# A change to a kernel

A Trainium2 kernel in Tile for eight cores. Each change is traced through the code before it is run; then its result is given, and at the end why.

## The inputs

From the reference program:

~~~python
D_MODEL = 1024
BATCH = 1
SEQ = 512
DEPTH = 2
HEAD_DIM = 64
NA_HEADS = 8
DIFF_HEADS = 4
GQA_Q_HEADS = 8
GQA_KV_HEADS = 2
BRANCH_WIDTH = 512
N_BRANCHES = 3
D_FF = 2816
GRID_W = 64
NA_WIN_ROWS = 8
NA_WIN_COLS = 16
WINDOW = 128
BLOCK = 128
T5_BUCKETS = 32
T5_MAX_DIST = 128
T5_HEADS = DIFF_HEADS + GQA_Q_HEADS
NEG_INF = -1e30
EPS = 1e-6
PROJ_SPLITS = (
    NA_HEADS * HEAD_DIM, NA_HEADS * HEAD_DIM, NA_HEADS * HEAD_DIM,
    DIFF_HEADS * 2 * HEAD_DIM, DIFF_HEADS * 2 * HEAD_DIM, DIFF_HEADS * 2 * HEAD_DIM,
    GQA_Q_HEADS * HEAD_DIM, GQA_KV_HEADS * HEAD_DIM, GQA_KV_HEADS * HEAD_DIM,
)
W_IN_COLS = sum(PROJ_SPLITS)
PROJ_OFFSETS = tuple(sum(PROJ_SPLITS[:i + 1]) for i in range(len(PROJ_SPLITS) - 1))
kernel_name = "hybrid_parallel_gated_encoder"
_drawn_inputs = setup_float32
def setup_float32(seed: int = 0) -> dict:
    key = jax.random.key(0)
    ks = jax.random.split(key, 16)
    def nrm(k, shape, scale):
        return jax.random.normal(k, shape, jnp.float32) * scale
    return {
        "x": nrm(ks[0], (BATCH, SEQ, D_MODEL), 1.0),
        "w_in": nrm(ks[1], (DEPTH, D_MODEL, W_IN_COLS), D_MODEL ** -0.5),
        "w_branch": nrm(ks[2], (DEPTH, N_BRANCHES, BRANCH_WIDTH, D_MODEL), BRANCH_WIDTH ** -0.5),
        "w_gate": nrm(ks[3], (DEPTH, D_MODEL, N_BRANCHES * D_MODEL), D_MODEL ** -0.5),
        "b_gate": nrm(ks[4], (DEPTH, N_BRANCHES * D_MODEL), 0.02),
        "w_o": nrm(ks[5], (DEPTH, D_MODEL, D_MODEL), D_MODEL ** -0.5),
        "norm_g": 1.0 + nrm(ks[6], (DEPTH, 3, D_MODEL), 0.02),
        "final_g": 1.0 + nrm(ks[7], (D_MODEL,), 0.02),
        "ffn_w_gate": nrm(ks[8], (DEPTH, 2, D_MODEL, D_FF), D_MODEL ** -0.5),
        "ffn_w_up": nrm(ks[9], (DEPTH, 2, D_MODEL, D_FF), D_MODEL ** -0.5),
        "ffn_w_down": nrm(ks[10], (DEPTH, 2, D_FF, D_MODEL), D_FF ** -0.5),
        "na_rpb": nrm(ks[11], (DEPTH, NA_HEADS, 2 * NA_WIN_ROWS - 1, 2 * NA_WIN_COLS - 1), 0.1),
        "diff_lambda": nrm(ks[12], (DEPTH, 4, HEAD_DIM), 0.1),
        "diff_subln_g": 1.0 + nrm(ks[13], (DEPTH, 2 * HEAD_DIM), 0.02),
        "gqa_sink": nrm(ks[14], (DEPTH, GQA_Q_HEADS), 0.5),
        "rel_bias_table": nrm(ks[15], (T5_BUCKETS, T5_HEADS), 0.1),
    }
def setup_float32(seed=0):
    import zlib
    import numpy as np
    out = dict(_drawn_inputs(seed))
    spreads = {}
    factors = {'b_gate': 8.0,
     'final_g': 2.855,
     'na_rpb': 6.242,
     'diff_lambda': 2.699,
     'diff_subln_g': 4.578,
     'gqa_sink': 8.0}
    for name, (base, spread) in spreads.items():
        noise = np.random.default_rng([zlib.crc32(name.encode()), seed]).standard_normal(out[name].shape)
        drawn = base * np.exp(spread * noise) if base else spread * noise
        out[name] = __import__('jax').numpy.asarray(drawn.astype(out[name].dtype))
    for name, factor in factors.items():
        out[name] = (out[name] * factor).astype(out[name].dtype)
    return out
def setup_inputs():
    return {k: jnp.asarray(v).astype(jnp.bfloat16) for k, v in setup_float32(0).items()}
~~~

## The kernel

This version passes the check below. Parts that the changes do not touch are left out, as marked.

~~~python
import math
import ml_dtypes
import numpy as np
from concourse import bass, mybir
BF = mybir.dt.bfloat16
F32 = mybir.dt.float32
ALU = mybir.AluOpType
ACT = mybir.ActivationFunctionType
GROUPS = [list(range(8))]
EPS = 1e-6
HT = 256
NEG = -1e30
# ... lines 13 to 47 left out
def kernel(tc, ins, outs):
    nc = tc.nc
    v, sc, gp, te, sy = nc.vector, nc.scalar, nc.gpsimd, nc.tensor, nc.sync
# ... lines 51 to 65 left out
    ):
        def psum(dtype=F32, n=512):
            return pp.tile([128, n], dtype, tag="ps", name="ps")
        def bc_cols(ap, n):
            return ap.unsqueeze(1).broadcast_to([ap.shape[0], n, ap.shape[1]])
        xa = [sp.tile([128, 2, 1024], BF, tag=f"got{s}", bufs=1, name="xa") for s in range(2)]
        def load_x(s):
            for b in range(2):
                t0 = s * HT + b * 128
                sy.dma_start(out=xa[s][:, b, :], in_=ins["x"][0, t0 : t0 + 128, :])
        load_x(0)
        ident = kp.tile([128, 128], BF, name="ident")
        sc.dma_start(out=ident[:], in_=d_ident[:, :])
        grow = kp.tile([8, 128], BF, name="grow")
        sc.dma_start(out=grow[:], in_=ins["norm_g"][0, 0].rearrange("(k p) -> k p", p=128))
        onehot = kp.tile([33, 1024], BF, name="onehot")
        sc.dma_start(out=onehot[:], in_=d_onehot[:, :])
        namask = kp.tile([128, 64], BF, name="namask")
        sc.dma_start(out=namask[:], in_=d_namask[:, :])
# ... lines 85 to 116 left out
        gfr = kp.tile([128, 128], BF, name="gfr")
# ... lines 118 to 145 left out
        def load_attn(l, part):
            if part == 0:
                win[l] = wp.tile([128, 8, 768], BF, tag="win", name=f"win{l}")
            w, src = win[l], ins["w_in"][l]
# ... lines 150 to 191 left out
        ones = kp.tile([128, 128], BF, name="ones")
# ... lines 193 to 195 left out
        ps = psum()
        for _ in range(8):
# ... lines 198 to 200 left out
        mhalf = kp.tile([128, 2], F32, name="mhalf")
# ... lines 202 to 213 left out
        def own_x():
            v.tensor_copy(identf[:], ident[:])
            ps = psum(BF, 1024)
            te.transpose(ps[:, 0:7], graw[:], ident[0:7, 0:7])
            v.tensor_copy(g32[:], ps[:, 0:7])
            v.tensor_scalar(hg32[:], g32[:], 0.5, None, ALU.mult)
            pt = psum(BF, 1024)
            for b in range(4):
                te.transpose(pt[:, b * 128 : (b + 1) * 128], xin[:, b, :], ident[:])
            for s in range(2):
                sc.copy(xres[s][:], pt[:, s * HT : (s + 1) * HT])
                next_xg(s, 1)
        def next_xg(s, gi):
            t = sp.tile([128, HT], F32, tag=f"xgo{s}", bufs=1, name="xgo")
            v.tensor_scalar(t[:], xres[s][:], g32[:, gi : gi + 1], None, ALU.mult)
            xgo[s] = t
        gk = kp.tile([128, 8], F32, name="gk")
        def first_g():
            ps = psum(BF, 1024)
            te.transpose(ps[:, 0:8], grow[:], ident[0:8, 0:8])
            v.tensor_copy(gk[:], ps[:, 0:8])
        def first(s):
            o = Half()
            def turn_x():
                o.bank = [psum(BF, 1024) for _ in range(2)]
                for k in range(8):
                    for b in range(2):
                        c0 = (k % 4) * HT + b * 128
                        te.transpose(
                            o.bank[k // 4][:, c0 : c0 + 128], xa[s][:, b, k * 128 : (k + 1) * 128], ident[:]
                        )
            def scale_x():
                o.xg = sp.tile([128, 8, HT], BF, tag=f"xg{s}", bufs=1, name="xg")
                for k in range(8):
                    src = o.bank[k // 4][:, (k % 4) * HT : (k % 4 + 1) * HT]
                    if k in (0, 1, 2, 4, 6):
                        v.tensor_scalar(o.xg[:, k, :], src, gk[:, k : k + 1], None, ALU.mult)
                    else:
                        sc.activation(o.xg[:, k, :], src, ACT.Copy, scale=gk[:, k : k + 1])
            def norm_x():
                ss = sp.tile([128, 2], F32, tag=f"rct{s}", bufs=1, name="ss")
                for b in range(2):
                    junk = sp.tile([128, 1024], BF, tag=f"yac{s}", bufs=1, name="junk")
                    sc.activation(junk[:], xa[s][:, b, :], ACT.Square, scale=1.0 / 32, accum_out=ss[:, b : b + 1])
                t = sp.tile([128, 2], F32, tag=f"rcu{s}", bufs=1, name="rcu")
# ... lines 259 to 265 stand in the diff
                replica_groups=GROUPS, shared_outs=[d for d, *_ in items], sems=len(items), stream=stream
            ) as cc:
                incs = []
                for sem, (d, s_, mode, pat) in zip(cc.sems, items):
# ... lines 270 to 288 stand in the diff
            bcasts(f"q{s}", [(o.sg[:], row[:], "repeat", "R p f -> S (R p) f")])
        def rcol(s, o):
            if hasattr(o, "rc"):
                return o.rc
            sg = o.sg
            ps = psum()
            for b in range(2):
                te.matmul(
                    ps[:, b : b + 1], lhsT=sg[:, b * 128 : (b + 1) * 128], rhs=inv[0:8, 0:1], start=True, stop=True
                )
            t = sp.tile([128, 2], F32, tag=f"rct{s}", bufs=1, name="rct")
            v.tensor_scalar(t[:], ps[:, 0:2], EPS, None, ALU.add)
            r = sp.tile([128, 2], F32, tag=f"rc{s}", name="rc")
            gp.tensor_tensor(r[:], t[:], mhalf[:, 0:2], ALU.pow)
            return r
        def rdiag(s, rc):
            dg = sp.tile([128, HT], BF, tag=f"rdg{s}", bufs=1, name="rdg")
            for b in range(2):
                v.tensor_scalar(dg[:, b * 128 : (b + 1) * 128], ident[:], rc[:, b : b + 1], None, ALU.mult)
            return dg
        def rbc(s, dg):
            ps = psum()
            te.matmul(ps[:, 0:HT], lhsT=ones[:], rhs=dg[:], start=True, stop=True)
            r = sp.tile([128, HT], F32, tag=f"r{s}", name="r")
            sc.copy(r[:], ps[:, 0:HT])
            return r
        MS = (128, 128, 96)
        def reduce_mm(got):
            ps = psum()
            for r_ in range(8):
                te.matmul(ps[:, 0:HT], lhsT=ident[:], rhs=got[:, r_, :], start=r_ == 0, stop=r_ == 7)
            return ps
        def ffn_half(s, l, i, inp, pend, first_=False, last=False):
            w, d = wgu[l, i], wd[l, i]
            banks, gus, sis, acts = {}, {}, {}, {}
            def up(j, e):
                if e == 0:
                    banks[j] = psum()
                for k in range(8):
                    te.matmul(
                        banks[j][:, e * HT : (e + 1) * HT],
                        lhsT=w[:, k, e * 352 + j * 128 : e * 352 + j * 128 + 128],
                        rhs=inp.xg[:, k, :],
# ... lines 332 to 334 left out
            def up_rest():
                banks[2] = psum()
# ... lines 337 to 346 left out
            def act_rest(rc):
                si = sp.tile([128, 2, 96], BF, tag=f"sr{s}", bufs=1, name="sr")
                t = sp.tile([128, 2, 96], BF, tag=f"tr{s}", bufs=1, name="tr")
                for b in range(2):
                    c0 = b * 192
                    sc.activation(si[:, b, :], banks[2][:, c0 : c0 + 96], ACT.Silu, scale=rc[:, b : b + 1])
                    v.scalar_tensor_tensor(
                        t[:, b, :], banks[2][:, c0 + 96 : c0 + 192], rc[:, b : b + 1], si[:, b, :], ALU.mult, ALU.mult
                    )
                return t
            def turn_rest(t):
                pt = psum(BF, 1024)
                for b in range(2):
                    te.transpose(pt[0:96, b * 128 : (b + 1) * 128], t[:, b, :], ident[:])
                a = sp.tile([128, HT], BF, tag=f"act{s}2", bufs=1, name="act")
                sc.copy(a[0:96], pt[0:96, 0:HT])
                acts[2] = a
            def gu(j):
                t = sp.tile([128, 2, HT], BF, tag=f"gu{s}", bufs=2, name="gu")
                v.tensor_tensor(t[:], banks[j][:].rearrange("p (e t) -> p e t", e=2), bc_cols(r[:], 2), ALU.mult)
                si = sp.tile([128, HT], BF, tag=f"si{s}", bufs=2, name="si")
                sc.activation(si[:], t[:, 0, :], ACT.Silu)
                gus[j], sis[j] = t, si
            def fin(j):
                a = sp.tile([128, HT], BF, tag=f"act{s}{j}", bufs=1, name="act")
                v.tensor_tensor(a[:], sis[j][:], gus[j][:, 1, :], ALU.mult)
                acts[j] = a
            if first_:
# ... lines 375 to 377 left out
                rc = rcol(s, inp)
            else:
                up_rest()
                rc = rcol(s, inp)
                up(0, 0)
                up(0, 1)
            dg = rdiag(s, rc)
            tr = act_rest(rc)
            if pend:
                pend.pre()
            r = rbc(s, dg)
            up(1, 0)
            gu(0)
            if pend:
                pend.red()
# ... lines 393 to 401 stand in the diff
                    pend.ssq()
                return last_down(d, acts)
            db = [psum() for _ in range(4)]
            first_mm = True
            for js in ((2, 0), (1,)):
                for q in range(4):
                    for e in range(2):
                        c0 = (2 * q + e) * 128
                        for j in js:
                            te.matmul(
                                db[q][:, e * HT : (e + 1) * HT],
                                lhsT=d[0 : MS[j], j, c0 : c0 + 128],
                                rhs=acts[j][0 : MS[j], :],
                                start=j == 2 and e == 0,
# ... lines 416 to 422 stand in the diff
                            pend.ssq()
            part = sp.tile([128, 8, HT], BF, tag=f"part{s}", bufs=1, name="part")
            for q in range(4):
                dst = part[:, 2 * q : 2 * q + 2, :].rearrange("p e t -> p (e t)")
                if q == 3:
                    v.tensor_copy(dst[:, 0:HT], db[q][:, 0:HT])
                    sc.copy(dst[:, HT:512], db[q][:, HT:512])
                elif q == 1:
                    v.tensor_copy(dst, db[q][:])
                else:
                    sc.copy(dst, db[q][:])
            got = sp.tile([128, 8, HT], BF, tag=f"got{s}", bufs=1, name="got")
            bcasts(f"a{s}", [(got[:], part[:], "rearrange", "R p S f -> S p R f")])
            return got
        def last_down(d, acts):
            gots = []
            for b in range(2):
                db = [psum(), psum()]
                for j in (2, 0, 1):
                    for m in range(8):
                        te.matmul(
# ... lines 444 to 450 left out
                part = sp.tile([128, 8, 128], BF, tag=f"part{b}", bufs=1, name="partb")
                sc.copy(part[:, 0:4, :].rearrange("p e t -> p (e t)"), db[0][:])
                v.tensor_copy(part[:, 4:8, :].rearrange("p e t -> p (e t)"), db[1][:])
                got = sp.tile([128, 8, 128], BF, tag=f"md{b}", bufs=1, name="gotb")
                bcasts(f"a{b}", [(got[:], part[:], "rearrange", "R p S f -> S p R f")])
                gots.append(got)
            return gots
        def own_turned():
            t = sp.tile([128, 4, 128], F32, tag="sx", bufs=4, name="xt")
            ps = psum()
            for b in range(4):
                te.transpose(
# ... lines 463 to 466 left out
        def final_tail(xt, blocks, got, ch):
            o, n = Half(), len(blocks)
            def red():
                o.ps = psum()
                for b in range(n):
                    for r_ in range(8):
                        te.matmul(
                            o.ps[:, b * 128 : (b + 1) * 128],
                            lhsT=got[:, r_, b * 128 : (b + 1) * 128],
                            rhs=ident[:],
                            start=r_ == 0,
                            stop=r_ == 7,
                        )
            def upd():
                y = sp.tile([128, n, 128], F32, tag="gr", bufs=3, name="y")
                for b, t in enumerate(blocks):
# ... lines 483 to 515 stand in the diff
            def pre():
                if got is None:
                    return
                o.t4 = sp.tile([128, 4, HT], BF, tag=f"yac{s}", bufs=1, name="t4")
                v.tensor_tensor(o.t4[:], got[:, 0:4, :], got[:, 4:8, :], ALU.add)
            def red():
                if got is None:
                    o.ps = mm()
                    return
# ... lines 525 to 535 stand in the diff
        def t5_vectors():
            for which, scr in ((0, scr_d), (1, scr_g)):
                vec = sp.tile([128, 1024], BF, tag=f"md{which}", bufs=1, name="vec")
                tb = tabs[:, which : which + 1].broadcast_to([33, 128])
                for hf in range(2):
                    ps = psum()
                    te.matmul(ps[:], lhsT=tb, rhs=onehot[:, hf * 512 : (hf + 1) * 512], start=True, stop=True)
                    sc.activation(vec[:, hf * 512 : (hf + 1) * 512], ps[:], ACT.Copy, scale=8.0)
# ... lines 544 to 554 left out
        def t5_end():
            nonlocal bdt
            bdt = kp.tile([128, 768], BF, name="bdt")
            v.tensor_scalar(bdt[:], t5w[:, 128:896], par[:, 0:1], None, ALU.mult)
            v.scalar_tensor_tensor(bdt[:], t5w[:, 0:768], par[:, 1:2], bdt[:], ALU.mult, ALU.add)
# ... lines 560 to 573 left out
        def na_end(l):
            nb = kp.tile([128, 15, 64], BF, name=f"nb{l}")
            for c0 in (0, 31, 62):
                n = min(31, 64 - c0)
                win_ = nraw[l][:, c0 : c0 + 465].rearrange("p (a b) -> p a b", b=31)[:, :, 0:n]
                v.scalar_tensor_tensor(
                    nb[:, :, c0 : c0 + n], win_, 8.0, bc_cols(namask[:, c0 : c0 + n], 15), ALU.mult, ALU.add
# ... lines 581 to 593 left out
            v.tensor_scalar(sg_[:], subg[:, l : l + 1], 1.0 - lam_init, None, ALU.mult)
            subs[l] = sg_
            h_ = kp.tile([128, 3], F32, name=f"hb{l}")
            v.tensor_scalar(h_[:], bgr[:, l, :], 0.5, None, ALU.mult)
            hb[l] = h_
            ns = kp.tile([128, 1], F32, name=f"nsink{l}")
            v.tensor_scalar(ns[:], sinkr[:, l : l + 1], -1.0, None, ALU.mult)
            nsink[l] = ns
        sx_g = [kp.tile([128, 400], F32, name=f"sxg{t}") for t in range(4)]
        def score_tile(name):
            return sp.tile([128, 512], F32, tag="sx", bufs=4, name=name)
        def ttr(ps, bias, init, out_s):
            nm = sp.tile([128, 1], F32, tag="nm", bufs=16, name="nm")
            v.tensor_tensor_reduce(
                out=out_s, in0=ps, in1=bias, scale=-0.125, scalar=init, op0=ALU.add, op1=ALU.min, accum_out=nm[:]
            )
            return nm
        def expo(out_s, n, nm, tag):
            p = sp.tile([128, 512], BF, tag="p" + tag, bufs=3, name="p")
            den = sp.tile([128, 1], F32, tag="den", bufs=12, name="den")
            sc.activation(p[:, 0:n], out_s[:, 0:n], ACT.Exp, bias=nm[:], scale=-1.0, accum_out=den[:])
            return p, den
        def diag(den, extra=None):
            ri = sp.tile([128, 1], F32, tag="ri", bufs=12, name="ri")
            v.reciprocal(ri[:], den[:])
            dg = sp.tile([128, 128], BF, tag="dg", bufs=8, name="dg")
            if extra is None:
                v.tensor_scalar(dg[:], ident[:], ri[:], None, ALU.mult)
            else:
                v.tensor_scalar(dg[:], ident[:], ri[:], extra, ALU.mult, ALU.mult)
            return dg
        def turn(p, dg, nb_, tag, eng=None):
            pt = psum()
            for kt in range(nb_):
                te.matmul(
                    pt[:, kt * 128 : (kt + 1) * 128],
                    lhsT=p[:, kt * 128 : (kt + 1) * 128],
                    rhs=dg[:],
                    start=True,
                    stop=True,
                )
            pb = sp.tile([128, 512], BF, tag="pt" + tag, bufs=3, name="pt")
            (eng or sc.copy)(pb[:, 0 : nb_ * 128], pt[:, 0 : nb_ * 128])
            return pb
        def attention(l, inp, pend, next_gi):
            w = win[l]
            kac = sp.tile([128, 512], BF, tag="kac", bufs=1, name="kac")
            kd = sp.tile([128, 512], BF, tag="kd", bufs=1, name="kd")
# ... lines 642 to 663 stand in the diff
                rs[s] = rbc(s, dg)
            def keep_kd(s):
                v.tensor_tensor(kd[:, s * HT : (s + 1) * HT], b2s[s][:, HT:512], rs[s][:], ALU.mult)
            def keep_kac(s):
                v.tensor_tensor(kac[:, s * HT : (s + 1) * HT], b1s[s][:, HT:512], rs[s][:], ALU.mult)
# ... lines 669 to 674 stand in the diff
                v.scalar_tensor_tensor(qs[s][:], q[:, 128:256], par[:, 1:2], q0[:], ALU.mult, ALU.add)
            def keep_qa(s):
                qa[s] = sp.tile([128, HT], BF, tag=f"qac{s}", bufs=1, name="qac")
                v.tensor_tensor(qa[s][:], b1s[s][:, 0:HT], rs[s][:], ALU.mult)
            bvs = {}
            def values(s, bs=(0, 1)):
                if s not in bvs:
                    bvs[s] = psum()
                bv = bvs[s]
                for b in bs:
                    for k in range(8):
                        te.matmul(
                            bv[:, b * 256 : (b + 1) * 256],
                            lhsT=inp[s].xg[:, k, b * 128 : (b + 1) * 128],
                            rhs=w[:, k, 512:768],
                            start=k == 0,
                            stop=k == 7,
                        )
                for b in bs:
                    sc.activation(
# ... lines 695 to 707 stand in the diff
                t_ = sp.tile([128, HT], F32, tag=f"tg{s}{b}", bufs=1, name="tg")
                sc.activation(t_[:], gr[:], ACT.Tanh, bias=hb[l][:, b : b + 1], scale=0.5)
                tg[s, b] = t_
            def one(out, lhsT, rhs):
                te.matmul(out, lhsT=lhsT, rhs=rhs, start=True, stop=True)
            def s_diff(out, s, c, k0, k1):
                one(out, qs[s][64 * c : 64 * c + 64, :], kd[64 * c : 64 * c + 64, k0:k1])
            def s_na(out, t, k0, k1):
                one(out, qa[t // 2][0:64, (t % 2) * 128 : (t % 2) * 128 + 128], kac[0:64, k0:k1])
            def s_gqa(out, t, k0, k1):
                one(out, qa[t // 2][64:128, (t % 2) * 128 : (t % 2) * 128 + 128], kac[64:128, k0:k1])
            def b_diff(s, k0, k1):
                return bdt[:, 256 - 256 * s + k0 : 256 - 256 * s + k1]
            def b_na(t, k0, k1):
                st = 7 - 2 * t + k0 // 64
                return nab[l][:, st : st + (k1 - k0) // 64, :].rearrange("p a b -> p (a b)")
            def b_gqa(t, k0, k1):
                o = 128 * (1 - t)
# ... lines 726 to 732 stand in the diff
                        te.matmul(
                            pt[:, kt * 128 : (kt + 1) * 128],
                            lhsT=p[:, kt * 128 : (kt + 1) * 128],
                            rhs=dg[:],
                            start=c == 0,
# ... lines 738 to 744 stand in the diff
                for kt in range(4):
                    te.matmul(
                        po[:, 0:128],
                        lhsT=ab[:, kt * 128 : (kt + 1) * 128],
                        rhs=vt[:, kt, 64:192],
# ... lines 750 to 770 stand in the diff
                te.matmul(pq[:, 0:128], lhsT=ob[:], rhs=dd[:], start=True, stop=True)
                dmsg = sp.tile([128, 128], BF, tag=f"dmsg{s}", bufs=1, name="dmsg")
                sc.activation(dmsg[:], pq[:, 0:128], ACT.Copy, scale=subs[l][:])
                yb = sp.tile([128, 8, 128], BF, tag=f"yb{s}", bufs=1, name="yb")
                bcasts(f"d{s}", [(yb[:], dmsg[:], "repeat", "R p f -> S p R f")])
                return yb
            def pv(py, half, b, pb, k0, nb_):
                r0, c0 = (0, 0) if half == 0 else (64, 192)
                for kt in range(nb_):
                    te.matmul(
                        py[r0 : r0 + 64, b * 128 : (b + 1) * 128],
                        lhsT=vt[:, k0 + kt, c0 : c0 + 64],
                        rhs=pb[:, kt * 128 : (kt + 1) * 128],
                        start=kt == 0,
                        stop=kt == nb_ - 1,
                    )
            def y_send(s, py):
                ymsg = sp.tile([128, HT], BF, tag=f"ymsg{s}", bufs=1, name="ymsg")
                sc.copy(ymsg[:], py[:, 0:HT])
                yac = sp.tile([128, 8, HT], BF, tag=f"yac{s}", bufs=1, name="yac")
                bcasts(f"y{s}", [(yac[:], ymsg[:], "repeat", "R p f -> S p R f")])
                return yac
            def branches(s, yac, yb):
                pa, pc, pb_ = psum(), psum(), psum()
                for r_ in range(8):
                    te.matmul(
                        pa[:, 0:HT], lhsT=wac[l][0:64, r_, :], rhs=yac[0:64, r_, :], start=r_ == 0, stop=r_ == 7
                    )
                    te.matmul(
                        pc[:, 0:HT], lhsT=wac[l][64:128, r_, :], rhs=yac[64:128, r_, :], start=r_ == 0, stop=r_ == 7
                    )
                for h in range(4):
                    te.matmul(
                        pb_[:, 0:HT],
                        lhsT=wbb[l][:, h, :],
                        rhs=yb[:, 2 * h : 2 * h + 2, :].rearrange("p a b -> p (a b)"),
                        start=h == 0,
                        stop=h == 3,
                    )
                ms = []
                for b, ps in ((0, pa), (2, pc), (1, pb_)):
                    m_ = sp.tile([128, HT], F32, tag=f"m{b}", name="m")
                    v.scalar_tensor_tensor(m_[:], tg[s, b][:], 1.0, ps[:, 0:HT], ALU.add, ALU.mult)
                    ms.append(m_)
                    if b == 2:
                        v.tensor_tensor(ms[0][:], ms[0][:], ms[1][:], ALU.add)
                mm = sp.tile([128, HT], BF, tag=f"mm{s}", bufs=1, name="mm")
                v.tensor_tensor(mm[:], ms[0][:], ms[2][:], ALU.add)
                md = sp.tile([128, 8, HT], BF, tag=f"md{s}", bufs=1, name="md")
                bcasts(f"m{s}", [(md[:], mm[:], "repeat", "R p f -> S p R f")])
                return md
            def out_mm(md):
                ps = psum()
                for r_ in range(8):
# ... lines 825 to 845 stand in the diff
            s_na(e1[:, 256:512], 0, 0, 256)
# ... lines 847 to 868 stand in the diff
            l1, l2, l3 = psum(), psum(), psum()
            s_diff(l1[:, 0:256], 0, 0, 256, 512)
            s_diff(l2[:, 0:256], 0, 1, 256, 512)
# ... lines 872 to 960 stand in the diff
            gate_out(1, 2)
# ... lines 962 to 968 stand in the diff
            return [t0, t1]
        def ffn(l, i, cur, pend, gi, between=None):
            got = ffn_half(0, l, i, cur[0], pend, first_=l == 0 and i == 0)
            ta = tail(0, gi, None, got)
# ... lines 973 to 975 left out
            return [ta, tail(1, gi, None, got_b)]
# ... lines 977 to 982 left out
        cur[0].red()
        cur[0].ssq()
        cur[0].upd()
# ... lines 986 to 1012 left out
        got = ffn_half(0, 1, 1, cur[0], cur[1])
        xt = own_turned()
        fa = final_tail(xt, (0, 1), got, 0)
# ... lines 1016 to 1026 stand in the diff
~~~

## The check

Each version is built for the chip and then run in the instruction-level simulator with its race detector on. The run must end, and the outputs must be finite and agree with the reference within bounds. A version can fail by a data race, a semaphore race, a deadlock, NaN or inf, wrong values, a read of memory that it has not written, or a refusal by the build. The simulator fills memory that was never written with NaN and refuses most reads of bytes that still belong to an earlier tile. Tile gives a tile its slot at its first write; tiles of one tag take their slots in the order in which the code first writes them, while other ready work may be reordered; a deadlock over slots is found when the kernel is built.

## Change 1, to the kernel above

~~~diff
--- before.py
+++ after.py
@@ -259,7 +259,8 @@
                 gp.tensor_scalar(t[:], ss[:], EPS, None, ALU.add)
                 o.rc = sp.tile([128, 2], F32, tag=f"rc{s}", name="rc")
                 gp.tensor_tensor(o.rc[:], t[:], mhalf[:, 0:2], ALU.pow)
-            o.pre, o.red, o.upd, o.ssq = lambda: None, turn_x, scale_x, norm_x
+            o.later = o.pre = o.msg = lambda: None
+            o.red, o.upd, o.ssq = turn_x, scale_x, norm_x
             return o
         def bcasts(stream, items):
             with tc.collective(
@@ -270,19 +271,19 @@
                     incs.append(cc.remote_dma_broadcast_einops(d, s_, remote_sem=sem, **{mode: pat}))
                 for sem, inc, (d, *_) in zip(cc.sems, incs, items):
                     cc.wait_inc(sem, inc, acquire=[d])
-        def add_term(s, gi, o, src):
+        def send_x(s, gi, o, src):
             msg = sp.tile([128, HT], BF, tag=f"msg{s}", bufs=1, name="msg")
             v.scalar_tensor_tensor(msg[:], src, hg32[:, gi : gi + 1], xgo[s][:], ALU.mult, ALU.add)
             o.xg = sp.tile([128, 8, HT], BF, tag=f"xg{s}", bufs=1, name="xg")
             bcasts(f"x{s}", [(o.xg[:], msg[:], "repeat", "R p f -> S p R f")])
+        def add_term(s, gi, o, src):
             v.scalar_tensor_tensor(xres[s][:], src, 0.5, xres[s][:], ALU.mult, ALU.add)
             o.sq = sp.tile([128, HT], BF, tag=f"sq{s}", bufs=1, name="sq")
             sc.activation(o.sq[:], xres[s][:], ACT.Square)
-            if gi < 6:
-                next_xg(s, gi + 1)
+            o.later = lambda: next_xg(s, gi + 1)
         def send_q(s, o):
             ps = psum()
-            te.matmul(ps[0:1, 0:HT], lhsT=ones[:, 0:1], rhs=o.sq[:], start=True, stop=True)
+            te.matmul(ps[:, 0:HT], lhsT=ones[:], rhs=o.sq[:], start=True, stop=True)
             row = sp.tile([1, HT], BF, tag=f"row{s}", bufs=1, name="row")
             sc.copy(row[:], ps[0:1, 0:HT])
             o.sg = sp.tile([8, HT], BF, tag=f"sg{s}", bufs=1, name="sg")
@@ -393,9 +394,13 @@
             turn_rest(tr)
             up(1, 1)
             if pend:
+                pend.msg()
+            fin(0)
+            if pend:
                 pend.upd()
-            fin(0)
             gu(1)
+            if pend:
+                pend.later()
             if last:
                 fin(1)
                 if pend:
@@ -416,7 +421,7 @@
                                 stop=j == 1,
                                 skip_group_check=True,
                             )
-                    if first_mm and q == 1:
+                    if first_mm and q == 2:
                         first_mm = False
                         fin(1)
                         if pend:
@@ -483,33 +488,34 @@
                     v.scalar_tensor_tensor(
                         y[:, b, :], o.ps[:, b * 128 : (b + 1) * 128], 0.5, xt[:, t, :], ALU.mult, ALU.add
                     )
-                msg = sp.tile([128, n, 128], BF, tag=f"msg{ch}", bufs=1, name="ymsg")
-                v.tensor_tensor(msg[:], y[:], bc_cols(gfr[:], n), ALU.mult)
-                o.out = sp.tile([128, 8, n, 128], BF, tag=f"xg{ch}", bufs=1, name="out")
-                bcasts(f"x{ch}", [(o.out[:].rearrange("p r b f -> p r (b f)"),
-                                   msg[:].rearrange("p b f -> p (b f)"), "repeat", "R p f -> S p R f")])
-                o.ss = sp.tile([128, n], F32, tag=f"rct{ch}", bufs=1, name="ss")
+                o.msg_ = sp.tile([128, n * 128 + 2 * n], BF, tag=f"ymsg{ch}", bufs=1, name="ymsg")
+                v.tensor_tensor(
+                    o.msg_[:, 0 : n * 128].rearrange("p (b f) -> p b f", b=n), y[:], bc_cols(gfr[:], n), ALU.mult
+                )
+                ss = o.msg_[:, n * 128 :].bitcast(F32)
                 for b in range(n):
                     junk = sp.tile([128, 128], BF, tag="dsq", name="junk")
-                    sc.activation(junk[:], y[:, b, :], ACT.Square, scale=1.0 / 32, accum_out=o.ss[:, b : b + 1])
-            def ssq():
-                o.sg = sp.tile([128, 8, n], F32, tag=f"sgf{ch}", bufs=1, name="sgf")
-                bcasts(f"q{ch}", [(o.sg[:], o.ss[:], "repeat", "R p f -> S p R f")])
+                    sc.activation(junk[:], y[:, b, :], ACT.Square, scale=1.0 / 32, accum_out=ss[:, b : b + 1])
+                o.out = sp.tile([128, 8, n * 130], BF, tag=f"xg{ch}", bufs=1, name="out")
+                bcasts(f"x{ch}", [(o.out[:], o.msg_[:], "repeat", "R p f -> S p R f")])
             def store():
                 t = sp.tile([128, n], F32, tag=f"rcu{ch}", bufs=1, name="rf")
-                v.tensor_reduce(t[:], o.sg[:].rearrange("p r b -> p b r"), mybir.AxisListType.X, ALU.add)
+                ss = o.out[:].bitcast(F32)[:, :, n * 64 :]
+                v.tensor_reduce(t[:], ss.rearrange("p r b -> p b r"), mybir.AxisListType.X, ALU.add)
                 t2 = sp.tile([128, n], F32, tag=f"rcv{ch}", bufs=1, name="rf2")
                 gp.tensor_scalar(t2[:], t[:], EPS, None, ALU.add)
                 rc = sp.tile([128, n], F32, tag=f"rc{ch}", name="rf3")
                 gp.tensor_tensor(rc[:], t2[:], mhalf[:, 0:n], ALU.pow)
                 for b, tb in enumerate(blocks):
                     res = sp.tile([128, 8, 128], BF, tag=f"yac{tb % 2}", bufs=1, name="res")
-                    v.tensor_scalar(res[:, 0:4, :], o.out[:, 0:4, b, :], rc[:, b : b + 1], None, ALU.mult)
-                    sc.activation(res[:, 4:8, :], o.out[:, 4:8, b, :], ACT.Copy, scale=rc[:, b : b + 1])
+                    src = o.out[:, :, b * 128 : (b + 1) * 128]
+                    v.tensor_scalar(res[:, 0:6, :], src[:, 0:6, :], rc[:, b : b + 1], None, ALU.mult)
+                    sc.activation(res[:, 6:8, :], src[:, 6:8, :], ACT.Copy, scale=rc[:, b : b + 1])
                     sy.dma_start(
                         out=outs[0][0, tb * 128 : tb * 128 + 128, :], in_=res[:].rearrange("p r f -> p (r f)")
                     )
-            o.pre, o.red, o.upd, o.ssq, o.store = lambda: None, red, upd, ssq, store
+            o.later = o.pre = o.upd = o.ssq = lambda: None
+            o.red, o.msg, o.store = red, upd, store
             return o
         def tail(s, gi, mm, got=None):
             o = Half()
@@ -525,11 +531,13 @@
                 o.ps = psum()
                 for r_ in range(4):
                     te.matmul(o.ps[:, 0:HT], lhsT=ident[:], rhs=o.t4[:, r_, :], start=r_ == 0, stop=r_ == 3)
+            def msg():
+                send_x(s, gi, o, o.ps[:, 0:HT])
             def upd():
                 add_term(s, gi, o, o.ps[:, 0:HT])
             def ssq():
                 send_q(s, o)
-            o.pre, o.red, o.upd, o.ssq = pre, red, upd, ssq
+            o.pre, o.red, o.msg, o.upd, o.ssq = pre, red, msg, upd, ssq
             return o
         nab, bdt, bgt, neglam, subs, hb, nsink, ebs, nraw = {}, None, None, {}, {}, {}, {}, {}, {}
         t5w = None
@@ -642,22 +650,22 @@
             vt = sp.tile([128, 4, 256], BF, tag="vt", bufs=1, name="vt")
             qa, qs, rs, rcs, b1s, b2s = {}, {}, {}, {}, {}, {}
             tg = {}
-            def proj_bank(s, c0):
-                bank = psum()
-                for e in (1, 0):
-                    for k in range(8):
-                        te.matmul(
-                            bank[:, e * HT : (e + 1) * HT],
-                            lhsT=w[:, k, c0 + e * 128 : c0 + e * 128 + 128],
-                            rhs=inp[s].xg[:, k, :],
-                            start=k == 0,
-                            stop=k == 7,
-                        )
-                return bank
+            def proj_part(s, bank, c0, e):
+                for k in range(8):
+                    te.matmul(
+                        bank[:, e * HT : (e + 1) * HT],
+                        lhsT=w[:, k, c0 + e * 128 : c0 + e * 128 + 128],
+                        rhs=inp[s].xg[:, k, :],
+                        start=k == 0,
+                        stop=k == 7,
+                    )
             def proj(s, pend=None):
-                b2s[s] = proj_bank(s, 256)
+                b2s[s], b1s[s] = psum(), psum()
+                proj_part(s, b2s[s], 256, 1)
+                proj_part(s, b1s[s], 0, 1)
                 rcs[s] = rcol(s, inp[s])
-                b1s[s] = proj_bank(s, 0)
+                proj_part(s, b2s[s], 256, 0)
+                proj_part(s, b1s[s], 0, 0)
                 dg = rdiag(s, rcs[s])
                 if pend:
                     pend.pre()
@@ -669,6 +677,8 @@
             def keep_qd(s):
                 q = sp.tile([128, HT], BF, tag=f"qd{s}", bufs=1, name="qd")
                 v.tensor_tensor(q[:], b2s[s][:, 0:HT], rs[s][:], ALU.mult)
+                return q
+            def pick_qd(s, q):
                 q0 = sp.tile([128, 128], BF, tag=f"q0{s}", bufs=1, name="q0")
                 v.tensor_scalar(q0[:], q[:, 0:128], par[:, 0:1], None, ALU.mult)
                 qs[s] = sp.tile([128, 128], BF, tag=f"qs{s}", bufs=1, name="qs")
@@ -695,13 +705,14 @@
                         vt[:, 2 * s + b, :], bv[:, b * 256 : (b + 1) * 256], ACT.Copy, scale=rcs[s][:, b : b + 1]
                     )
             gbank = {}
-            def gate(s, b):
-                ps = psum()
-                for k in range(8):
+            def gate(s, b, part=None):
+                if part in (None, 0):
+                    gbank[s, b] = psum()
+                ps = gbank[s, b]
+                for k in range(8) if part is None else range(4 * part, 4 * part + 4):
                     te.matmul(
                         ps[:, 0:HT], lhsT=wgt[l][:, k, b, :], rhs=inp[s].xg[:, k, :], start=k == 0, stop=k == 7
                     )
-                gbank[s, b] = ps
             def gate_out(s, b):
                 gr = sp.tile([128, HT], F32, tag="gr", bufs=3, name="gr")
                 v.tensor_tensor(gr[:], gbank[s, b][:, 0:HT], rs[s][:], ALU.mult)
@@ -726,7 +737,7 @@
                 return bgt[:, o + k0 : o + k1]
             GK = ((0, 256), (0, 384), (128, 512), (256, 512))
             BIG = 1e30
-            def turn_diff(e0, g0, e1_, g1):
+            def turn_diff(e0, g0, e1_, g1, eng=None):
                 pt = psum()
                 for kt in range(4):
                     for c, (p, dg) in enumerate(((e0[0], g0), (e1_[0], g1))):
@@ -738,7 +749,7 @@
                             stop=c == 1,
                         )
                 ab = sp.tile([128, 512], BF, tag="ptd", bufs=2, name="ptd")
-                sc.copy(ab[:], pt[:])
+                (eng or sc.copy)(ab[:], pt[:])
                 return ab
             def pv_diff(ab):
                 po = psum()
@@ -750,21 +761,22 @@
                         start=kt == 0,
                         stop=kt == 3,
                     )
+                return po
+            def sub_norm(po):
                 sq = sp.tile([128, 128], BF, tag="dsq", name="dsq")
                 ss = sp.tile([128, 1], F32, tag="dss", name="dss")
-                sc.activation(sq[:], po[:, 0:128], ACT.Square, scale=128.0**-0.5, accum_out=ss[:])
-                t1 = sp.tile([128, 1], F32, tag="dt1", name="dt1")
-                gp.tensor_scalar(t1[:], ss[:], EPS, None, ALU.add)
+                ob = sp.tile([128, 128], BF, tag="dob", name="dob")
+                sc.copy(ob[:], po[:, 0:128])
+                v.tensor_tensor_reduce(
+                    out=sq[:], in0=po[:, 0:128], in1=ob[:], scale=1.0 / 128, scalar=EPS,
+                    op0=ALU.mult, op1=ALU.add, accum_out=ss[:],
+                )
                 rd = sp.tile([128, 1], F32, tag="drd", name="drd")
-                gp.tensor_tensor(rd[:], t1[:], mhalf[:, 0:1], ALU.pow)
-                return po, rd
-            def sub_out(po):
-                ob = sp.tile([128, 128], BF, tag="dob", name="dob")
-                v.tensor_copy(ob[:], po[0][:, 0:128])
-                return ob
-            def sub_dd(po):
+                gp.tensor_tensor(rd[:], ss[:], mhalf[:, 0:1], ALU.pow)
+                return ob, rd
+            def sub_dd(rd):
                 dd = sp.tile([128, 128], BF, tag="ddg", name="ddg")
-                v.tensor_scalar(dd[:], ident[:], po[1][:], None, ALU.mult)
+                v.tensor_scalar(dd[:], ident[:], rd[:], None, ALU.mult)
                 return dd
             def sub_send(s, ob, dd):
                 pq = psum()
@@ -825,21 +837,18 @@
                     te.matmul(ps[:, 0:HT], lhsT=wo[l][:, r_, :], rhs=md[:, r_, :], start=r_ == 0, stop=r_ == 7)
                 return ps
             proj(0, pend)
-            if pend:
-                pend.red()
+            pend.red()
             keep_kd(0)
-            if pend:
-                pend.upd()
+            pend.msg()
             values(0)
-            keep_qd(0)
+            pick_qd(0, keep_qd(0))
             keep_kac(0)
             keep_qa(0)
-            if pend:
-                pend.ssq()
-            gate(0, 0)
+            pend.upd()
             for t in range(4):
                 n = GK[t][1] - GK[t][0]
                 v.tensor_copy(sx_g[t][:, n : n + 1], nsink[l][:])
+            gate(0, 0, 0)
             e1, e2, e3, e4 = psum(), psum(), psum(), psum()
             s_diff(e1[:, 0:256], 0, 0, 0, 256)
             s_diff(e2[:, 0:256], 0, 1, 0, 256)
@@ -847,22 +856,24 @@
             s_gqa(e2[:, 256:512], 0, 0, 256)
             s_na(e3[:, 0:256], 1, 0, 256)
             s_gqa(e4[:, 0:256], 1, 0, 256)
+            pend.ssq()
+            gate(0, 0, 1)
             xd = [score_tile("sxd") for _ in range(2)]
             xn = [score_tile("sxn") for _ in range(2)]
+            ng0 = ttr(e2[:, 256:512], b_gqa(0, 0, 256), nsink[l][:], sx_g[0][:, 0:256])
             nd0 = ttr(e1[:, 0:256], b_diff(0, 0, 256), BIG, xd[0][:, 0:256])
             nd1 = ttr(e2[:, 0:256], b_diff(0, 0, 256), BIG, xd[1][:, 0:256])
             nn0 = ttr(e1[:, 256:512], b_na(0, 0, 256), BIG, xn[0][:, 0:256])
-            ng0 = ttr(e2[:, 256:512], b_gqa(0, 0, 256), nsink[l][:], sx_g[0][:, 0:256])
             nn1 = ttr(e3[:, 0:256], b_na(1, 0, 256), BIG, xn[1][:, 0:256])
             ng1 = ttr(e4[:, 0:256], b_gqa(1, 0, 256), nsink[l][:], sx_g[1][:, 0:256])
             eg0 = expo(sx_g[0], 257, ng0, "g")
-            gate(0, 1)
             gate_out(0, 0)
-            gate_out(0, 1)
             gg0 = diag(eg0[1])
+            pend.later()
             if l == 0:
                 na_end(1)
             proj(1)
+            tg0 = turn(eg0[0], gg0, 2, "g")
             keep_kd(1)
             keep_kac(1)
             values(1, (0,))
@@ -872,89 +883,90 @@
             s_na(l1[:, 256:512], 0, 256, 512)
             s_gqa(l2[:, 256:384], 1, 256, 384)
             s_na(l3[:, 0:256], 1, 256, 512)
-            keep_qd(1)
             nd0 = ttr(l1[:, 0:256], b_diff(0, 256, 512), nd0[:], xd[0][:, 256:512])
             ed0 = expo(xd[0], 512, nd0, "d")
             nd1 = ttr(l2[:, 0:256], b_diff(0, 256, 512), nd1[:], xd[1][:, 256:512])
             ed1 = expo(xd[1], 512, nd1, "d")
             values(1, (1,))
-            keep_qa(1)
             nn0 = ttr(l1[:, 256:512], b_na(0, 256, 512), nn0[:], xn[0][:, 256:512])
             en0 = expo(xn[0], 512, nn0, "n")
-            ps_d = [psum(), psum()]
-            for c in range(2):
-                s_diff(ps_d[c][:], 1, c, 0, 512)
-            tg0 = turn(eg0[0], gg0, 2, "g")
-            gd0 = diag(ed0[1])
             nn1 = ttr(l3[:, 0:256], b_na(1, 256, 512), nn1[:], xn[1][:, 256:512])
-            gd1 = diag(ed1[1], neglam[l][:])
             en1 = expo(xn[1], 512, nn1, "n")
-            gate(0, 2)
             ng1 = ttr(l2[:, 256:384], b_gqa(1, 256, 384), ng1[:], sx_g[1][:, 256:384])
             eg1 = expo(sx_g[1], 385, ng1, "g")
-            td = turn_diff(ed0, gd0, ed1, gd1)
+            gate(0, 1)
+            gd0 = diag(ed0[1])
+            qd1 = keep_qd(1)
+            gd1 = diag(ed1[1], neglam[l][:])
+            td = turn_diff(ed0, gd0, ed1, gd1, v.tensor_copy)
             gn0 = diag(en0[1])
-            xd = [score_tile("sxd") for _ in range(2)]
-            nd0 = ttr(ps_d[0][:], b_diff(1, 0, 512), BIG, xd[0][:])
-            ps_n, ps_g = [None, None], [None, None]
-            ps_n[0] = psum()
-            s_na(ps_n[0][:], 2, 0, 512)
             tn0 = turn(en0[0], gn0, 4, "n")
+            gate(0, 2, 0)
+            pod = pv_diff(td)
             gn1 = diag(en1[1])
+            tn1 = turn(en1[0], gn1, 4, "n", v.tensor_copy)
             gg1 = diag(eg1[1])
-            pod = pv_diff(td)
-            ed0 = expo(xd[0], 512, nd0, "d")
-            tn1 = turn(en1[0], gn1, 4, "n", v.tensor_copy)
-            ob = sub_out(pod)
-            nd1 = ttr(ps_d[1][:], b_diff(1, 0, 512), BIG, xd[1][:])
-            dd = sub_dd(pod)
+            ob, rd = sub_norm(pod)
             tg1 = turn(eg1[0], gg1, 3, "g")
-            ed1 = expo(xd[1], 512, nd1, "d")
+            gate(0, 2, 1)
+            pick_qd(1, qd1)
             py = psum()
             pv(py, 1, 0, tg0, 0, 2)
             pv(py, 0, 0, tn0, 0, 4)
             pv(py, 0, 1, tn1, 0, 4)
+            pv(py, 1, 1, tg1, 0, 3)
+            dd = sub_dd(rd)
+            yac0 = y_send(0, py)
             yb0 = sub_send(0, ob, dd)
-            pv(py, 1, 1, tg1, 0, 3)
-            yac0 = y_send(0, py)
+            keep_qa(1)
+            ps_d = [psum(), psum()]
+            for c in range(2):
+                s_diff(ps_d[c][:], 1, c, 0, 512)
+            ps_n, ps_g = [psum(), psum()], [psum(), psum()]
+            s_na(ps_n[0][:], 2, 0, 512)
+            s_gqa(ps_g[0][:, 0:384], 2, 128, 512)
+            xd = [score_tile("sxd") for _ in range(2)]
             xn = [score_tile("sxn") for _ in range(2)]
+            nd0 = ttr(ps_d[0][:], b_diff(1, 0, 512), BIG, xd[0][:])
+            ed0 = expo(xd[0], 512, nd0, "d")
+            gate(1, 0)
+            nd1 = ttr(ps_d[1][:], b_diff(1, 0, 512), BIG, xd[1][:])
+            ed1 = expo(xd[1], 512, nd1, "d")
+            s_na(ps_n[1][:], 3, 0, 512)
+            s_gqa(ps_g[1][:, 0:256], 3, 256, 512)
             nn0 = ttr(ps_n[0][:], b_na(2, 0, 512), BIG, xn[0][:])
             en0 = expo(xn[0], 512, nn0, "n")
-            ps_n[1], ps_g[0], ps_g[1] = psum(), psum(), psum()
-            s_na(ps_n[1][:], 3, 0, 512)
-            s_gqa(ps_g[0][:, 0:384], 2, 128, 512)
-            s_gqa(ps_g[1][:, 0:256], 3, 256, 512)
             gd0 = diag(ed0[1])
-            gd1 = diag(ed1[1], neglam[l][:])
             nn1 = ttr(ps_n[1][:], b_na(3, 0, 512), BIG, xn[1][:])
             en1 = expo(xn[1], 512, nn1, "n")
-            gate(1, 0)
-            gate_out(0, 2)
-            td = turn_diff(ed0, gd0, ed1, gd1)
+            gd1 = diag(ed1[1], neglam[l][:])
             ng0 = ttr(ps_g[0][:, 0:384], b_gqa(2, 128, 512), nsink[l][:], sx_g[2][:, 0:384])
             eg0 = expo(sx_g[2], 385, ng0, "g")
+            gate(1, 1)
+            td = turn_diff(ed0, gd0, ed1, gd1, v.tensor_copy)
             gn0 = diag(en0[1])
             ng1 = ttr(ps_g[1][:, 0:256], b_gqa(3, 256, 512), nsink[l][:], sx_g[3][:, 0:256])
             eg1 = expo(sx_g[3], 257, ng1, "g")
-            gate(1, 1)
+            gate_out(0, 1)
+            gate_out(0, 2)
+            md0 = branches(0, yac0, yb0)
+            pod = pv_diff(td)
+            tn0 = turn(en0[0], gn0, 4, "n")
             gn1 = diag(en1[1])
-            pod = pv_diff(td)
-            md0 = branches(0, yac0, yb0)
-            tn0 = turn(en0[0], gn0, 4, "n")
+            ob, rd = sub_norm(pod)
+            tn1 = turn(en1[0], gn1, 4, "n", v.tensor_copy)
             gg0 = diag(eg0[1])
-            ob = sub_out(pod)
+            tg0 = turn(eg0[0], gg0, 3, "g")
             gg1 = diag(eg1[1])
-            tn1 = turn(en1[0], gn1, 4, "n", v.tensor_copy)
-            tg0 = turn(eg0[0], gg0, 3, "g")
-            dd = sub_dd(pod)
             tg1 = turn(eg1[0], gg1, 2, "g")
             py = psum()
             pv(py, 0, 0, tn0, 0, 4)
-            yb1 = sub_send(1, ob, dd)
             pv(py, 0, 1, tn1, 0, 4)
             pv(py, 1, 0, tg0, 1, 3)
             pv(py, 1, 1, tg1, 2, 2)
+            dd = sub_dd(rd)
             yac1 = y_send(1, py)
+            yb1 = sub_send(1, ob, dd)
             gate_out(1, 0)
             gate_out(1, 1)
             gate(1, 2)
@@ -962,7 +974,9 @@
             warm_table(ACT.Silu)
             t0 = tail(0, next_gi, lambda: out_mm(md0))
             t0.red()
+            t0.msg()
             t0.upd()
+            t0.later()
             md1 = branches(1, yac1, yb1)
             t0.ssq()
             t1 = tail(1, next_gi, lambda: out_mm(md1))
@@ -1016,11 +1030,9 @@
         gots = ffn_half(1, 1, 1, cur[1], fa, last=True)
         fb = [final_tail(xt, (2 + b,), gots[b], 1 - b) for b in range(2)]
         fb[0].red()
-        fb[0].upd()
-        fb[0].ssq()
+        fb[0].msg()
         fa.store()
         fb[1].red()
-        fb[1].upd()
-        fb[1].ssq()
+        fb[1].msg()
         fb[0].store()
         fb[1].store()
~~~

### Trace

1. The hunks, in order.
- `first`: adds `later`/`msg` no-ops.
- `add_term`: split into `send_x` (tags `msg`, `xg`) and `add_term` (`xres`, `sq`). `next_xg` becomes `o.later`, and `gi < 6` goes.
- `send_q`: a 128-row output in its bank.
- `ffn_half`: `msg`, `fin(0)`, `upd`, `gu(1)`, `later`. `fin(1)` moves to `q == 2`.
- `final_tail`: the sums ride in the message (tags `ymsg{ch}`, `xg{ch}`); the q exchange goes.
- `proj`, `keep_qd`/`pick_qd`, `gate` parts, `turn_diff` engine, `sub_norm`: split or rewritten.
- The attention order is rearranged, and the end of the kernel is adapted.

2. Is every method present where called? `first` sets `later`, `pre`, `msg`. `final_tail` sets `later`, `pre`, `upd`, `ssq` to no-ops and `msg` to the old `upd` body. `tail` sets all but `later`, which `add_term` sets inside `upd`. In `ffn_half` the order is `pend.msg()`, `pend.upd()`, `gu(1)`, `pend.later()`; in attention `pend.upd()` precedes `pend.later()`; for `t0` it is `upd` then `later`. So `later` exists at each call. `if pend:` was dropped in attention; `ffn` returns two Half objects, though the call itself is left out.

3. Does `gi + 1` leave `g32`? `ps[:, 0:7]` fills columns 0 to 6. Six norms stand inside the two layers, so tails carry gi 1 to 5 and the last FFN half goes to `final_tail`. `later` at gi 5 reads column 6. In range.

4. Does `send_x` read the right `xgo`? `own_x` makes the first with gi 1. Each later tile is written by `later`, after its own half's `send_x` has read the old one and after `add_term` has updated `xres`. Half 1 at attention's end is returned as `t1`, and its `later` runs in the next `ffn_half`. The bufs=1 tag `xgo{s}` alternates write and read without a cycle.

5. `xg{s}` has one slot. In `ffn_half(0)` the pending half writes `xg1`, whose old readers belong to the previous phase. In attention `t0.msg()` writes `xg0` after `values(0)`, all of `gate(0, *)` and `proj(0)`. In the last `ffn_half(1)`, `fa` writes `xg0` after half 0's `up` calls. Every old reader is emitted earlier, and each broadcast names its destination in `shared_outs`.

6. `send_q`: `lhsT=ones[:]` gives 128 equal-sum rows of 256 columns, 1 KiB of a bank. Only row 0 is copied. The value is unchanged if the columns of `ones` are equal; its fill is left out, but `rbc` uses it whole as a broadcast.

7. `fin(1)` at `q == 2`: the first `js` pass is (2, 0), which reads `acts[2]` and `acts[0]`; `fin(0)` precedes it. The pass (1,) starts after q 3, so `acts[1]` exists. With `last`, `fin(1)` still comes first.

8. `final_tail` bytes, n = 2: `o.msg_` is 260 bf16, 520 B. Columns 0 to 255 are written by DVE. `[:, 256:]` starts at byte 512, and its 4 bf16 become 2 fp32, each written by one `accum_out`. No byte is left unwritten. `o.out` is [128, 8, 260]; as fp32 a row holds 130 and `n * 64` = 128 leaves columns 128 and 129. For n = 1: 130 bf16, 65 fp32, column 64. The row pitch of 520 or 260 B is a multiple of 4, so the fp32 reads are aligned.

9. Could the fp32 bits be harmed as bf16? The broadcast has bf16 on both sides, so nothing is cast; the Trainium skill lists casting as a feature for differing dtypes. Some low halves can form bf16 NaN patterns, but no instruction computes on them as bf16: `src` stops at column n*128. Whether a finite test would look at a DMA's raw elements is not shown. A residual risk.

10. Slots at the end: `fb[0]` uses ch 1 and `fb[1]` uses ch 0. `fa.store()` reads `xg0` before `fb[1].msg()` reuses it; `fb[0]` takes `xg1` after half 1's last `up`. `ymsg0` likewise follows the earlier broadcast. Space: `xg0` grows 64 B, `ymsg` 8 B before padding, while `sgf` and `dt1` go; small.

11. `sub_norm` operands: `in0` is PSUM and `in1=ob` is SBUF. The Trainium skill's PSUM page allows VectorE only one PSUM tensor input, and that holds. `ss` is fp32 and `sq` bf16 in SBUF. In the existing `ttr`, `scalar` seeds the reduction, so here ss = EPS + sum(po * ob)/128, the former mean square plus EPS. GpSimd's `pow` reads SBUF only. ACT's copy of `po` and DVE's read share a bank, but DVE also needs `ob`, which orders them. Rounding one factor to bf16 moves the sum by well under a percent.

12. PSUM groups: in `proj` a bank's e=1 group ends before its e=0 begins. `gate(0, 0, 0)` runs k 0 to 3 and part 1 runs k 4 to 7, with `start` at 0 and `stop` at 7; between them only other banks are written. For `py`, groups run one after another, and per the skill `first_mm` clears bits, not data, so finished groups survive.

13. Live banks, against the 16 KiB of eight. First stretch: `b2s`, `b1s`, `o.ps`, `bv` is 4. Then g00 and e1 to e4 is 5, plus `send_q` 6. Second: `b2s1`, `b1s1`, `bv1`, l1 to l3 is 6. After the l reads: `b1s1`, g01, g02, `po` and a turn bank is 5. Third: g01, g02, two `ps_d`, `ps_n[0]`, `ps_g[0]`, g10 is 7. `nd0` and `nd1` then free `ps_d` before `ps_n[1]` and `ps_g[1]`, which brings 7 again. `gate(1, 1)` follows `nn0`, `nn1` and `ng0`: g01, g02, g10, `ps_g[1]`, g11 is 5. After `gate_out(0, 1)` and `(0, 2)`, `branches` adds three to g10 and g11: 5. None waits on a later one.

14. Names before reads: `qs[1]` by `pick_qd(1, qd1)` before `s_diff(..., 1, c, ...)`; `qa[1]` by `keep_qa(1)` before `s_na(..., 2, ...)`; `tg[0, 0..2]` before `branches(0, ...)`; all `vt` blocks before `pv_diff`. `sx` has 4 slots: the first four tiles are read by `expo` before the second four are written. `ptg` has 3, and `pv` frees the first two. The new y-then-d order is the same on all cores, and `rd` precedes both.

15. Forecast. No step ended in a fault. The riskiest access is the fp32 sum inside the bf16 message; the aligned bitcast at column n*128 with both broadcast sides bf16 closes it as code. What remains are the raw-bit patterns of step 9 and a possible builder objection to the new reduce. Passing is expected.

Verdict before the run: it passes the check (chance of passing: 80 in 100).

### Result

The version produced NaN or inf.

~~~text
concourse.bass_interp.WorkerFailure: Worker process crashed during simulation: 2 (exit code 1), 4 (exit code 1), 5 (exit code 1), 6 (exit code 1), 7 (exit code 1), 8 (exit code 1)
Worker 2 raised bass_rust.NonfiniteError: ymsg_2986 has 1 nan elements, 0.0030048076923076925%
(The other workers' errors are in this exception's `raised`, and on stderr.)
~~~

## Trying a fix

Step 9 named this as a residual risk. For n = 2, `ymsg` holds 128 * 260 = 33280 bf16 elements, and one is 0.0030048 per cent: half of a finite fp32 sum counted as bf16. The message must be declared and sent as fp32, in whose words finite bf16 pairs stay finite.

~~~diff
--- before.py
+++ after.py
@@ -489,17 +489,18 @@
                         y[:, b, :], o.ps[:, b * 128 : (b + 1) * 128], 0.5, xt[:, t, :], ALU.mult, ALU.add
                     )
-                o.msg_ = sp.tile([128, n * 128 + 2 * n], BF, tag=f"ymsg{ch}", bufs=1, name="ymsg")
+                o.msg_ = sp.tile([128, n * 65], F32, tag=f"ymsg{ch}", bufs=1, name="ymsg")
                 v.tensor_tensor(
-                    o.msg_[:, 0 : n * 128].rearrange("p (b f) -> p b f", b=n), y[:], bc_cols(gfr[:], n), ALU.mult
+                    o.msg_[:, 0 : n * 64].bitcast(BF).rearrange("p (b f) -> p b f", b=n),
+                    y[:], bc_cols(gfr[:], n), ALU.mult,
                 )
-                ss = o.msg_[:, n * 128 :].bitcast(F32)
+                ss = o.msg_[:, n * 64 :]
                 for b in range(n):
                     junk = sp.tile([128, 128], BF, tag="dsq", name="junk")
                     sc.activation(junk[:], y[:, b, :], ACT.Square, scale=1.0 / 32, accum_out=ss[:, b : b + 1])
-                o.out = sp.tile([128, 8, n * 130], BF, tag=f"xg{ch}", bufs=1, name="out")
+                o.out = sp.tile([128, 8, n * 65], F32, tag=f"xg{ch}", bufs=1, name="out")
                 bcasts(f"x{ch}", [(o.out[:], o.msg_[:], "repeat", "R p f -> S p R f")])
             def store():
                 t = sp.tile([128, n], F32, tag=f"rcu{ch}", bufs=1, name="rf")
-                ss = o.out[:].bitcast(F32)[:, :, n * 64 :]
+                ss = o.out[:, :, n * 64 :]
                 v.tensor_reduce(t[:], ss.rearrange("p r b -> p b r"), mybir.AxisListType.X, ALU.add)
                 t2 = sp.tile([128, n], F32, tag=f"rcv{ch}", bufs=1, name="rf2")
@@ -509,5 +510,5 @@
                 for b, tb in enumerate(blocks):
                     res = sp.tile([128, 8, 128], BF, tag=f"yac{tb % 2}", bufs=1, name="res")
-                    src = o.out[:, :, b * 128 : (b + 1) * 128]
+                    src = o.out[:].bitcast(BF)[:, :, b * 128 : (b + 1) * 128]
                     v.tensor_scalar(res[:, 0:6, :], src[:, 0:6, :], rc[:, b : b + 1], None, ALU.mult)
                     sc.activation(res[:, 6:8, :], src[:, 6:8, :], ACT.Copy, scale=rc[:, b : b + 1])
~~~

Both broadcast sides become fp32. A word made of two bf16 values takes its exponent from the upper one, so finite pairs stay finite, and the sums are read at their own dtype. Bytes are unchanged: 130 words for n = 2 and 65 for n = 1. The new risk is the bitcast to a narrower dtype on the slice and on the three-dimensional tile. A fault hidden behind the NaN, or wrong values, is less likely. Chance of passing: 85 in 100.

The patched version passed the check.

The run confirms that holding and sending the sums as fp32 passes the check; it was not run on a chip. It quiets the check: the same bytes travel in the same layout and order, and no value changes. It gives up no overlap and no part of the change. "The message must be declared and sent as fp32" is too strong: the separate fp32 exchange of the sums that the change removed would also keep them out of a bf16 tile, though it was not run with the rest of the change. The six edited places, in two hunks, were tested only together.

## Why change 1 failed

The simulator judged the elements of the message, an intermediate, as bf16, the dtype in which it was declared and sent. This follows from the message's element count and from the repair. Before the change `o.ss` and `o.sg` were F32 tiles of their own, so the fp32 bits of these sums were never counted as bf16.

On a chip only the checker objects: both broadcast sides have one dtype, so the bytes move uncast, and `store` reads the sums as fp32.

The trace in hindsight. Step 9 reached the place and left it as a residual risk: "Whether a finite test would look at a DMA's raw elements is not shown." It rested on no instruction computing on those elements as bf16, yet the check lists NaN or inf among the failures, and the tile is declared `BF`. Counting would have shown that the fault was nearly certain once elements are tested. A low half is a bf16 NaN in 254 of its 65536 patterns, so 256 low halves per core give about 0.99 NaN, and nearly eight over eight cores for `fa` alone, before either `fb` message.

Step 8's layout arithmetic is right, but proves only position and alignment. Step 15's "closes it as code" therefore closed the wrong question, and 80 was too high for a fault nearly certain to appear once elements are tested. The "possible builder objection to the new reduce" did not come about: the run got past the build, and the patched version keeps `sub_norm` unchanged.

To carry over. When fp32 values or other raw bits are packed through a bitcast into a floating-point tile of another dtype, count how many of the tile's elements can read as NaN or inf under the simulator's finite check; for fp32 values in a bf16 tile these are the low halves. Packing finite bf16 pairs into an fp32 tile does not have that risk.
